# A change to a kernel

A Trainium2 kernel in Tile for eight cores. Each change is traced through the code before it is run; then its result is given, and at the end why.

## The inputs

From the reference program:

~~~python
D_MODEL = 1024
BATCH = 1
SEQ = 1024
DEPTH = 2
N_MIXERS = 4
GROUP_W = D_MODEL // N_MIXERS
CONV_K = 31
S5_CH = 16
S5_GROUPS = GROUP_W // S5_CH
S5_STATE = 64
SHORT_K = 3
DA_HEADS = 4
DA_VDIM = GROUP_W // DA_HEADS
DA_QKDIM = DA_VDIM // 2
ROT_DIM = DA_QKDIM // 4
ROPE_THETA = 500000.0
Q_BLOCK = 128
FFN_HIDDEN = -(-8 * D_MODEL // (3 * 256)) * 256
IN_CONF = 2 * GROUP_W
IN_S5 = GROUP_W
IN_SC = 3 * GROUP_W
IN_DA = 3 * GROUP_W
OFF_S5 = IN_CONF
OFF_SC = OFF_S5 + IN_S5
OFF_DA = OFF_SC + IN_SC
IN_TOTAL = OFF_DA + IN_DA
DEEPNORM_ALPHA = (2.0 * DEPTH) ** 0.25
DEEPNORM_BETA = (8.0 * DEPTH) ** -0.25
LN_EPS = 1e-5
kernel_name = "hybrid_parallel_mixer_encoder"
~~~

The reference program's inputs, by name, type and shape, before any split over the cores:

~~~text
x: bfloat16 [1, 1024, 1024]
w_in: bfloat16 [2, 1024, 2304]
w_out: bfloat16 [2, 1024, 1024]
conf_dw_w: bfloat16 [2, 31, 256]
conf_dw_b: bfloat16 [2, 256]
conf_ln_g: bfloat16 [2, 256]
conf_ln_b: bfloat16 [2, 256]
s5_a_re: bfloat16 [2, 2, 16, 64]
s5_a_im: bfloat16 [2, 2, 16, 64]
s5_log_step: bfloat16 [2, 2, 16]
s5_b_re: bfloat16 [2, 2, 16, 64, 16]
s5_b_im: bfloat16 [2, 2, 16, 64, 16]
s5_c_re: bfloat16 [2, 2, 16, 16, 64]
s5_c_im: bfloat16 [2, 2, 16, 16, 64]
s5_d: bfloat16 [2, 256]
s5_w_glu: bfloat16 [2, 256, 256]
s5_b_glu: bfloat16 [2, 256]
sc_conv_w: bfloat16 [2, 3, 256]
da_lq1: bfloat16 [2, 32]
da_lk1: bfloat16 [2, 32]
da_lq2: bfloat16 [2, 32]
da_lk2: bfloat16 [2, 32]
da_subln_g: bfloat16 [2, 64]
ln1_g: bfloat16 [2, 1024]
ln1_b: bfloat16 [2, 1024]
w_ffn1: bfloat16 [2, 1024, 2816]
w_ffn3: bfloat16 [2, 1024, 2816]
w_ffn2: bfloat16 [2, 2816, 1024]
ln2_g: bfloat16 [2, 1024]
ln2_b: bfloat16 [2, 1024]
~~~

## The kernel

This version passes the check below. Parts that the changes do not touch are left out, as marked.

~~~python
import math
from contextlib import nullcontext
import ml_dtypes
import numpy as np
import concourse.bass as bass
from concourse import mybir
from concourse.replica_groups import get_cc_xor_peer_info
A = mybir.AluOpType
F = mybir.ActivationFunctionType
X = mybir.AxisListType.X
BF = mybir.dt.bfloat16
F32 = mybir.dt.float32
DEPTH = 2
ALPHA = (2.0 * DEPTH) ** 0.25
EPS = 1e-5
GROUPS = [list(range(8))]
FCH = [(0, 512), (512, 512), (1024, 512), (1536, 512), (2048, 512), (2560, 256)]
C_ID, C_AL, C_PM, C_ON, C_EB, C_J31, C_J3, C_MK, C_END = 0, 128, 256, 384, 512, 752, 799, 830, 846
def input_shard_spec():
    return {}
def _const_table():
    t = np.zeros((128, C_END), np.float32)
# ... lines 23 to 42 left out
        pos = 8.0 * np.arange(128) + r
# ... lines 44 to 66 left out
def _body(tc, nc, ins, outs, pid, cst_d, rope_d, sb, sb2, ring, psb, pso, psa):
    class Pin:
        def __init__(self, eng):
            self.eng, self.on = eng, False
        def __getattr__(self, nm):
            f = getattr(self.eng, nm)
            def call(*a, **k):
                r = f(*a, **k)
                return tc.keep_in_program_order(r) if self.on and nm != "dma_start" else r
            return call
    V, S, G = Pin(nc.vector), Pin(nc.scalar), nc.gpsimd
    class PE:
        pin = False
        def matmul(self, *a, **k):
            r = nc.tensor.matmul(*a, **k)
            return tc.keep_in_program_order(r) if self.pin else r
        def transpose(self, *a, **k):
            r = nc.tensor.transpose(*a, **k)
            return tc.keep_in_program_order(r) if self.pin else r
    T = PE()
    def bank(shape, dt=F32):
        return psb.tile(shape, dt, name="bank", tag="bank")
    def bank_a(shape, dt=F32):
        return psa.tile(shape, dt, name="acc", tag="acc")
    def bank2(shape, dt=F32):
        return psb.tile(shape, dt, name="st", tag="st")
    wq = []
    def wdma(out, in_):
        d = nc.sync.dma_start(out=out, in_=in_)
        if len(wq) >= 2:
            tc.add_manual_dep(
                d.ins, wq[-2].ins.name,
                mybir.DependencyInfo(mybir.DependencyClass.Sync, mybir.DependencyReason.DATA),
                reason="pace",
            )
        wq.append(d)
    cst = sb.tile([128, C_END], BF, name="cst")
    S.dma_start(out=cst[:], in_=cst_d[:, :])
    xr = sb.tile([128, 1024], BF, name="xr", tag="xh")
# ... lines 106 to 109 left out
    ident = cst[:, C_ID:C_ID + 128]
# ... lines 111 to 114 left out
    def ebig(j):
        return cst[0:16, C_EB + (7 - j) * 16:C_EB + (7 - j) * 16 + 128]
    def load_wi(l):
        wi = sb.tile([128, 8, 2304], BF, name="wi", tag="wi")
        src = ins["w_in"][l].rearrange("(k p) e -> p k e", p=128)
        for c0, c1 in ((1792, 2048), (1536, 1792), (2048, 2304), (0, 256), (256, 512), (512, 768),
                       (768, 1024), (1024, 1280), (1280, 1536)):
            wdma(wi[:, :, c0:c1], src[:, :, c0:c1])
        return wi
    def load_wo(l):
        wg = sb.tile([128, 2, 256], BF, name="wg", tag="wg")
        wdma(wg[:], ins["s5_w_glu"][l].rearrange("(t p) e -> p t e", p=128))
        wo = sb.tile([128, 6, 1024], BF, name="wo", tag="wo")
        src = ins["w_out"][l, 0:768].rearrange("(t p) e -> p t e", p=128)
        for t in (0, 2, 4):
            wdma(wo[:, t:t + 2, :], src[:, t:t + 2, :])
        wod = sb.tile([64, 4, 1024], BF, name="wod", tag="wod")
        wdma(wod[:], ins["w_out"][l, 768:1024].rearrange("(h e) d -> e h d", h=4))
        return wg, wo, wod
    def load_chunk(l, f):
        o, w = FCH[f]
        w1 = ring.tile([128, 8, 512], BF, name="w1", tag="w1")
        w3 = ring.tile([128, 8, 512], BF, name="w3", tag="w3")
        w2 = ring.tile([128, 4, 1024], BF, name="w2", tag="w2")
        s1 = ins["w_ffn1"][l].rearrange("(k p) e -> p k e", p=128)
        s3 = ins["w_ffn3"][l].rearrange("(k p) e -> p k e", p=128)
        s2 = ins["w_ffn2"][l].rearrange("(j p) e -> p j e", p=128)
        for dst, src in ((w1, s1), (w3, s3)):
            for h in range(0, 8, 4):
                wdma(dst[:, h:h + 4, 0:w], src[:, h:h + 4, o:o + w])
        n = w // 128
        for h in range(0, n, 2):
            wdma(w2[:, h:h + 2, :], s2[:, o // 128 + h:o // 128 + h + 2, :])
        return w1, w3, w2
    wi0 = load_wi(0)
    rope = sb.tile([128, 256], F32, name="rope")
    S.dma_start(out=rope[:], in_=rope_d[bass.ds(pid, 1)].rearrange("o p c -> (o p) c"))
    an = sb.tile([8, 3, 128], BF, name="an")
    for i, nm in enumerate(("s5_a_re", "s5_a_im")):
        S.dma_start(out=an[:, i, 0:64], in_=ins[nm].rearrange("l d (t g) n -> g (l d t) n", t=2)[bass.ds(pid, 1)].rearrange("o a n -> (o a) n"))
    ls = sb.tile([8, 1], BF, name="ls")
    S.dma_start(out=ls[:], in_=ins["s5_log_step"].rearrange("l d (t g) -> g (l d t)", t=2)[bass.ds(pid, 1)].rearrange("o (a u) -> (o a) u", u=1))
    cn = sb.tile([16, 2, 8, 64], BF, name="cn", tag="r2")
    bn = sb.tile([64, 2, 8, 16], BF, name="bn")
# ... lines 159 to 162 left out
    cw = sb.tile([31, 2, 2, 16], BF, name="cw")
    sw = sb.tile([3, 2, 2, 16], BF, name="sw")
    for l in range(DEPTH):
        G.dma_start(out=cw[:, l], in_=ins["conf_dw_w"][l].rearrange("k (t g p) -> g k t p", t=2, g=8)[bass.ds(pid, 1)].rearrange("o k t p -> (o k) t p"))
        G.dma_start(out=sw[:, l], in_=ins["sc_conv_w"][l].rearrange("k (t g p) -> g k t p", t=2, g=8)[bass.ds(pid, 1)].rearrange("o k t p -> (o k) t p"))
    lq = sb.tile([1, 4, 64], BF, name="lq")
    for i, nm in enumerate(("da_lq1", "da_lq2", "da_lk1", "da_lk2")):
        G.dma_start(out=lq[:, i, :], in_=ins[nm].rearrange("l (o d) -> o (l d)", o=1))
    sd = sb.tile([16, 4], BF, name="sd")
    prow = sb.tile([128, 128], BF, name="prow")
    V.memset(prow[:], 0.0)
    onesf = sb.tile([128, 128], F32, name="onesf")
    V.memset(onesf[:], 1.0)
    ones1 = onesf[0:1, :]
    magic = sb.tile([128, 1], F32, name="magic")
    V.memset(magic[:], 12582912.0)
    nmagic = sb.tile([128, 1], F32, name="nmagic")
    V.memset(nmagic[:], -12582912.0)
    mhalf = sb.tile([128, 4], F32, name="mhalf")
    V.memset(mhalf[:], -0.5)
    vsrc = sb.tile([128, 8, 65], BF, name="vsrc")
    V.memset(vsrc[:], 1.0)
    qkd = sb.tile([128, 8, 192], BF, name="qkd")
    V.memset(qkd[64:128, :, :], 0.0)
    V.memset(qkd[64:65, :, 0:128], 1.0)
    Q = [sb.tile([128, 8, 64], BF, name=f"Q{c}") for c in range(2)]
    V.memset(Q[0][:], 0.0)
    V.memset(Q[1][:], 0.0)
    mt = sb.tile([128, 8, 65], BF, name="mt")
    V.memset(mt[:], 0.0)
    yc = sb.tile([128, 4, 128], BF, name="yc")
    ys = sb.tile([128, 4, 128], BF, name="ys")
    V.memset(yc[:], 0.0)
    V.memset(ys[:], 0.0)
    cio = sb.tile([128, 128], F32, name="cio")
    V.tensor_tensor_scan(cio[:], onesf[:], onesf[:], -1.0, op0=A.mult, op1=A.add)
    def load_small():
        nc.sync.dma_start(out=sd[:], in_=ins["s5_d"].rearrange("l (t g p) -> g p (l t)", t=2, g=8)[bass.ds(pid, 1)].rearrange("o p a -> (o p) a"))
        for i, nm in enumerate(("ln1_g", "ln1_b", "ln2_g", "ln2_b")):
            nc.sync.dma_start(out=prow[16 * i:16 * i + 16, :], in_=ins[nm].rearrange("l (k p) -> (l k) p", p=128))
        for i, nm in enumerate(("conf_dw_b", "conf_ln_g", "conf_ln_b", "s5_b_glu")):
            nc.sync.dma_start(out=prow[64 + 4 * i:68 + 4 * i, :], in_=ins[nm].rearrange("l (k p) -> (l k) p", p=128))
        nc.sync.dma_start(out=prow[80:82, 0:64], in_=ins["da_subln_g"][:, :])
    def transpose8(src, gcol=None, bcol=None):
# ... lines 207 to 209 left out
        dst = sb2.tile([128, 8, 128], BF, name="xT", tag="xT")
# ... lines 211 to 221 left out
    T.pin = V.on = S.on = True
    xT = transpose8(xr)
    def prep_rows(pbank):
        ptp = pbank([128, 128], BF)
        T.transpose(ptp[:], prow[:], ident)
        prt = sb.tile([128, 128], F32, name="prt")
        V.tensor_copy(prt[:], ptp[:])
        hbg = sb.tile([128, 4], F32, name="hbg")
        V.tensor_scalar(hbg[:], prt[:, 76:80], 0.5, None, op0=A.mult)
        subg = sb.tile([64, 2], F32, name="subg")
        for l in range(DEPTH):
            li = 0.8 - 0.6 * math.exp(-0.3 * l)
            V.tensor_scalar(subg[:, l:l + 1], prt[0:64, 80 + l:81 + l], 1.0 - li, None, op0=A.mult)
        return prt, hbg, subg
    def pt_(nm, shape, dt=F32):
        return sb.tile(shape, dt, name=nm, tag=nm)
    def tt(E, o, a, b, op):
        E.tensor_tensor(o, a, b, op=op)
    scratch = {}
    def new_scratch(E, *parts):
        scratch[E] = parts
    def cmul(orr, oi, ar, ai, br, bi, shape, E=None):
        E = E or V
        sz = int(np.prod(shape[1:]))
        def tv(i):
            v = scratch[E][i][:, 0:sz]
            if len(shape) == 3:
                return v.rearrange("p (a b) -> p a b", a=shape[1])
            if len(shape) == 4:
                return v.rearrange("p (a b c) -> p a b c", a=shape[1], b=shape[2])
            return v
# ... lines 253 to 258 left out
    MAGIC = 12582912.0
    def reduce_(out, k, x, tmp):
        G.tensor_scalar(k, x, 1.0 / (2 * math.pi), MAGIC, op0=A.mult, op1=A.add)
        G.tensor_scalar(k, k, MAGIC, None, op0=A.subtract)
        G.tensor_scalar(tmp, k, -6.28125, None, op0=A.mult)
        G.tensor_scalar(k, k, -0.0019353071795864769, None, op0=A.mult)
        G.tensor_tensor(out, tmp, x, op=A.add)
        G.tensor_tensor(out, out, k, op=A.add)
    class Prep:
        W = 8
        def __init__(self, pf):
            self.pf = pf
            self.ap = pt_("ap", [128, 3, 8])
            self.sc = pt_("sc", [128, 18, 8])
            self.r8 = pt_("r8", [128, 8])
        def mul(self, o, a, b):
            tt(V, o, a, b, A.mult)
        def first(self):
            mul, ap, r8 = self.mul, self.ap, self.r8
            V.tensor_copy(an[:, 0:2, 64:128], an[:, 0:2, 0:64])
            V.tensor_copy(an[:, 2, :], ls[:].broadcast_to([8, 128]))
            pa = self.pf[:, 0:24].rearrange("p (i w) -> p i w", i=3)
            for i in range(3):
                T.matmul(pa[:, i, :], lhsT=an[:, i, :], rhs=ident[0:8, 0:8], start=True, stop=True)
            V.tensor_copy(ap[:], pa)
# ... lines 284 to 302 left out
        def sines(self):
            rr, sn, sh = (self.sc[:, i, :] for i in range(4, 7))
            S.activation(sn, rr, F.Sin)
            S.activation(sh, rr, F.Sin, scale=0.5)
        def trig(self, l, pool, tag):
            d, r8 = P[l], self.r8
            ct, st = pt_("ct", [128, 4, 128]), pt_("st", [128, 4, 128])
            an_ = pool.tile([128, 4, 128], F32, name=tag, tag=tag)
            d["ct"], d["st"] = ct, st
            for a in range(4):
                if a == 2:
                    yield
                S.activation(st[:, a, :], cio[:], F.Copy, scale=r8[:, 4 * l + a:4 * l + a + 1])
            yield
            V.tensor_scalar(ct[:], st[:], 1.0 / (2 * math.pi), MAGIC, op0=A.mult, op1=A.add)
            V.tensor_scalar(ct[:], ct[:], MAGIC, None, op0=A.subtract)
            V.scalar_tensor_tensor(an_[:], ct[:], -6.28125, st[:], op0=A.mult, op1=A.add)
            V.scalar_tensor_tensor(an_[:], ct[:], -0.0019353071795864769, an_[:], op0=A.mult, op1=A.add)
            V.tensor_scalar(an_[:], an_[:], 3.1415925, -3.1415925, op0=A.min, op1=A.max)
            yield
            S.activation(st[:], an_[:], F.Sin)
            d["sin"] = S.activation(ct[:], an_[:], F.Sin, scale=0.5)
        def cosine(self, l):
            ct = P[l]["ct"]
            S.activation(ct[:], ct[:], F.Square)
            S.activation(ct[:], ct[:], F.Identity, bias=onesf[:, 0:1], scale=-2.0)
        def c_stack(self, pb):
            pcn = pb[0:64, 160:416].rearrange("p (i c) -> p i c", i=2)
            for i in range(2):
                for a in range(8):
                    T.matmul(pcn[:, i, a * 16:a * 16 + 16], lhsT=cn[:, i, a, :], rhs=ident[0:16, 0:16], start=True, stop=True)
            cc = pt_("cc", [128, 2, 8, 16])
            ccf = cc[:].rearrange("p i a q -> p i (a q)")
            S.copy(ccf[0:64], pcn)
            S.mul(ccf[64:128, 0], pcn[:, 1], -1.0)
            S.copy(ccf[64:128, 1], pcn[:, 0])
            self.cc = cc
        def b_stack(self):
            bs = pt_("bs", [128, 2, 8, 16])
            S.copy(bs[0:64], bn[:])
            S.copy(bs[64:128, 0], bn[:, 1])
            S.mul(bs[64:128, 1], bn[:, 0], -1.0)
            self.bs = bs
        def lam(self):
            le = self.le
            lam0 = pt_("lam0", [1, 2])
            for l in range(DEPTH):
                li = 0.8 - 0.6 * math.exp(-0.3 * l)
                V.scalar_tensor_tensor(lam0[:, l:l + 1], le[:, 1, 1, l:l + 1], -li, le[:, 1, 0, l:l + 1], op0=A.add, op1=A.subtract)
            self.lam0 = lam0
        def lam_row(self):
            lam0, pl = self.lam0, self.pf[:, 24:26]
            T.matmul(pl, lhsT=ones1, rhs=lam0[:], start=True, stop=True)
            nlam = pt_("nlam", [128, 2])
            V.tensor_copy(nlam[:], pl)
            for l in range(DEPTH):
                P[l]["nlam"] = nlam[:, l:l + 1]
        def abar(self):
# ... lines 361 to 376 left out
            PA = pt_("PA", [128, 2, 9, 8])
# ... lines 378 to 394 left out
        def powers(self):
            Ar, Ai = self.Ar, self.Ai
            cmul(Ar[:, 2, :], Ai[:, 2, :], Ar[:, 1, :], Ai[:, 1, :], Ar[:, 1, :], Ai[:, 1, :], [128, 8])
            for (o, s_, m, w) in ((3, 1, 2, 2), (5, 1, 4, 4)):
                shp = [128, w, 8]
                cmul(Ar[:, o:o + w, :], Ai[:, o:o + w, :], Ar[:, s_:s_ + w, :], Ai[:, s_:s_ + w, :],
                     Ar[:, m, :].unsqueeze(1).broadcast_to(shp), Ai[:, m, :].unsqueeze(1).broadcast_to(shp), shp)
        def b_bar(self):
            bs = self.bs
            bb = pt_("bb", [128, 2, 8, 16])
            shp = [128, 8, 16]
            cmul(bb[:, 0], bb[:, 1], bs[:, 0], bs[:, 1], self.fr.unsqueeze(2).broadcast_to(shp),
                 self.fi.unsqueeze(2).broadcast_to(shp), shp)
            bbb = pt_("bbb", [128, 8, 16], BF)
            S.copy(bbb[:], bb[:, 0])
            self.bb, self.bbb = bb, bbb
        def conv_a(self, l, pf):
            self.wts = []
            for (w, K, J, n0, o, nm) in ((cw, 31, C_J31, 47, 0, "MC"), (sw, 3, C_J3, 31, 94, "MS")):
                pw = pf[0:16, o:o + 2 * n0].rearrange("p (t n) -> p t n", t=2)
                for t in range(2):
                    T.matmul(pw[:, t, :], lhsT=w[:, l, t, :], rhs=cst[0:K, J:J + n0], start=True, stop=True)
                wts = pt_("wts" + nm, [16, 2, n0], BF)
                S.copy(wts[:], pw)
                self.wts.append(wts)
        def conv_b(self, l, pf):
            for (wts, nb, o, nm) in zip(self.wts, (40, 24), (0, 94), ("MC", "MS")):
                pws = pf[:, o:o + 2 * nb].rearrange("p (t n) -> p t n", t=2)
                for j in range(8):
                    T.matmul(pws, lhsT=ebig(j), rhs=wts[:, :, 7 - j:7 - j + nb], start=j == 0, stop=j == 7)
                wsb = pt_("wsb" + nm, [128, 2 * nb])
                S.copy(wsb[:], pws.rearrange("p t b -> p (t b)"))
                M = pt_(nm, [128, 2, nb, 16], BF)
                tt(G, M[:].rearrange("p t b q -> p (t b) q"), wsb[:].unsqueeze(2).broadcast_to([128, 2 * nb, 16]),
                   mask16.unsqueeze(1).broadcast_to([128, 2 * nb, 16]), A.mult)
                P[l][nm] = M
        def expand(self, l, which, dr, E):
            d = P[l]
            if which == "wt":
                if dr == 0:
                    d["wt"] = sb.tile([128, 2, 4, 8, 16], BF, name="wt", tag="wt")
# ... lines 436 to 450 left out
        def decay(self, l):
            rho = pt_("rho", [128, 4, 128])
            S.copy(rho[:], self.rho8[:, 4 * l:4 * l + 4].unsqueeze(2).broadcast_to([128, 4, 128]))
            V.memset(rho[:, :, 0:1], 0.0)
            P[l]["rho"] = rho
        def vec(self, l, Ew, Ev):
            self.cosine(l)
            self.decay(l)
            for which, E in (("wt", Ew), ("vv", Ev)):
                for dr in range(2):
                    self.expand(l, which, dr, E)
        def mat(self, l, pbank):
            d, bbb = P[l], self.bbb
            vv, wt = d["vv"], d["wt"]
            wri = pt_("wri", [128, 2, 4, 128], BF)
            for i in range(2):
                ptw = pbank([128, 4, 128], BF)
                for a in range(4):
                    T.transpose(ptw[:, a, :], wt[:, i, a].rearrange("p j q -> p (j q)"), ident)
                S.copy(wri[:, i], ptw[:])
            d["wri"] = wri
        def skip(self, l, pbank):
            d, bbb, vv = P[l], self.bbb, P[l]["vv"]
            kall = pt_("kall", [16, 2, 240], BF)
            pk = pbank([16, 2, 240])
            for t in range(2):
                vf = vv[:, 0, t].rearrange("p s q -> p (s q)")
                vb = vv[:, 0, 2 + t].rearrange("p s q -> p (s q)")
                T.matmul(pk[:, t, 0:128], lhsT=bbb[:, 4 * l + 2 + t, :], rhs=vb[:, 16:144], start=True, stop=False, skip_group_check=True)
                T.matmul(pk[:, t, 112:128], lhsT=bbb[:, 4 * l + t, :], rhs=vf[:, 0:16], start=False, stop=False, skip_group_check=True)
                T.matmul(pk[:, t, 128:240], lhsT=bbb[:, 4 * l + t, :], rhs=vf[:, 16:128], start=False, stop=True, skip_group_check=True)
            sdf = pt_("sdf", [16, 4])
            V.tensor_copy(sdf[:], sd[:])
            S.copy(kall[:], pk[:])
            for t in range(2):
                V.scalar_tensor_tensor(kall[:, t, 112:128], ident[0:16, 0:16], sdf[:, 2 * l + t:2 * l + t + 1], pk[:, t, 112:128],
                                       op0=A.mult, op1=A.add)
            self.kall = kall
        def toep(self, l, pbank):
            kall = self.kall
            pm = pbank([128, 2, 128])
            for j in range(8):
                T.matmul(pm[:], lhsT=ebig(j), rhs=kall[:, :, (7 - j) * 16:(7 - j) * 16 + 128], start=j == 0, stop=j == 7)
            mm = pt_("mm", [128, 2, 128], BF)
            S.copy(mm[:], pm[:])
            P[l]["mm"] = mm
    P = [{}, {}]
    def heat(n, after=None):
        with tc.issue_after(after.ins) if after is not None else nullcontext():
            ph = bank2([128, 512])
            for _ in range(n):
                T.matmul(ph[:], lhsT=ident, rhs=cst[:, 0:512], start=True, stop=True)
    def mm8(out, wi, c0, xT, w=128):
        for k in range(8):
            T.matmul(out, lhsT=wi[:, k, c0:c0 + w], rhs=xT[:, k, :], start=k == 0, stop=k == 7)
    def layernorm(acc):
        st6 = sb2.tile([128, 2, 6], F32, name="st6", tag="st6")
        for i in range(2):
            V.bn_stats(st6[:, i, :], acc[i][:])
        mv = sb2.tile([128, 4], F32, name="mv", tag="mv")
        V.bn_aggr(mv[:, 0:2], st6[:].rearrange("p a b -> p (a b)"))
        V.tensor_scalar(mv[:, 2:3], mv[:, 1:2], EPS, None, op0=A.add)
        G.tensor_tensor(mv[:, 3:4], mv[:, 2:3], mhalf[:, 0:1], op=A.pow)
        V.scalar_tensor_tensor(mv[:, 2:3], mv[:, 0:1], -1.0, mv[:, 3:4], op0=A.mult, op1=A.mult)
        return mv
    def normalize(acc, mv, dst):
        S.activation(dst[:, 0:512], acc[0][:], F.Identity, bias=mv[:, 2:3], scale=mv[:, 3:4])
        V.tensor_scalar(dst[:, 512:1024], acc[1][:], mv[:, 0:1], mv[:, 3:4], op0=A.subtract, op1=A.mult)
    def residual(xT_):
        acc = [psa.tile([128, 512], F32, name="acc", tag="acc") for _ in range(2)]
        for k in range(8):
            T.matmul(acc[k // 4][:, (k % 4) * 128:(k % 4) * 128 + 128], lhsT=xT_[:, k, :], rhs=alphaI,
                     start=k % 4 == 0, stop=False, skip_group_check=True)
        return acc
    class QKV:
        def __init__(self, l, wi, xT):
            self.wi, self.xT = wi, xT
            self.t1 = sb.tile([128, 4, 128], BF, name="t1", tag="sa1")
            self.t2 = sb.tile([128, 4, 128], BF, name="t2", tag="sa2")
            self.qsrc = sb.tile([64, 8, 192], BF, name="qsrc", tag="qsrc")
        def proj(self, h):
            pq = bank([128, 2, 128])
            for i in range(2):
                mm8(pq[:, i, :], self.wi, (1792, 1536)[h] + 128 * i, self.xT)
            hs = slice(2 * h, 2 * h + 2)
            shp = [128, 2, 128]
            V.tensor_tensor(self.t2[:, hs], pq[:], rope[:, 128:256].unsqueeze(1).broadcast_to(shp), op=A.mult)
            V.tensor_tensor(self.t1[:, hs], pq[:], rope[:, 0:128].unsqueeze(1).broadcast_to(shp), op=A.mult)
        def rot(self, h):
            pp = bank([128, 2, 128])
            hs = slice(2 * h, 2 * h + 2)
            T.matmul(pp[:], lhsT=perm, rhs=self.t2[:, hs], start=True, stop=False)
            T.matmul(pp[:], lhsT=ident, rhs=self.t1[:, hs], start=False, stop=True)
            q5 = self.qsrc[:].rearrange("p (t hh hf) c -> p t hh hf c", t=2, hh=2)
            for hh in range(2):
                src = pp[64 * hh:64 * hh + 64]
                if h == 0:
                    dst, src = q5[:, :, hh, :, 0:128], src.unsqueeze(2).broadcast_to([64, 2, 2, 128])
                else:
                    dst, src = q5[:, :, hh, :, 128:192], src.rearrange("p t (f c) -> p t f c", f=2)
# ... lines 551 to 554 left out
        def val(self):
            pv = bank2([128, 4, 64])
            for k in range(8):
                T.matmul(pv[:], lhsT=self.xT[:, k, :], rhs=self.wi[:, k, 2048:2304], start=k == 0, stop=k == 7)
            v4 = vsrc[:].rearrange("p (h f) c -> p h f c", f=2)
            S.copy(v4[:, :, :, 0:64], pv[:].unsqueeze(2).broadcast_to([128, 4, 2, 64]))
        def send(self):
            vd = sb.tile([128, 8, 65], BF, name="vd", tag="vd")
            with tc.collective(replica_groups=GROUPS, shared_outs=[qkd[0:64], vd[:]], sems=2) as cc:
                s1, s2 = cc.sems
                i1 = cc.remote_dma_broadcast_einops(qkd[0:64], self.qsrc[:], remote_sem=s1, rearrange="R p S c -> S p R c")
                i2 = cc.remote_dma_broadcast_einops(vd[:], vsrc[:], remote_sem=s2, rearrange="R p S c -> S p R c")
                cc.wait_inc(s1, i1, acquire=[qkd[0:64]])
                cc.wait_inc(s2, i2, acquire=[vd[:]])
            return vd
    class Z:
        def __init__(self, l, wi, xT):
            self.l, self.wi, self.xT = l, wi, xT
            self.pb = bank if l == 0 else bank2
            self.zsrc = sb.tile([128, 6, 128], BF, name="zsrc", tag="zsrc")
            self.bgt = sb.tile([128, 2, 128], BF, name="bgt", tag="bgt")
        def glu(self, i):
            if i == 0:
                self.pa = self.pb([128, 4, 128])
            for j in (2 * i, 2 * i + 1):
                mm8(self.pa[:, j, :], self.wi, j * 128, self.xT)
            if i == 1:
                tg = sb.tile([128, 2, 128], F32, name="tg", tag="sa3")
                self.tg = tg
                if self.l:
                    self.gate()
        def gate(self):
            tg = self.tg
            S.activation(tg[:], self.pa[:, 2:4, :], F.Tanh, scale=0.5)
            V.scalar_tensor_tensor(self.zsrc[:, 0:2, :], tg[:], 1.0, self.pa[:, 0:2, :], op0=A.add, op1=A.mult)
        def ub(self, i):
            if i == 0:
                self.pu = bank([128, 4, 128])
            for j in (2 * i, 2 * i + 1):
                mm8(self.pu[:, j, :], self.wi, 512 + j * 128, self.xT)
            S.copy((self.zsrc[:, 2:4, :], self.bgt[:])[i], self.pu[:, 2 * i:2 * i + 2, :])
        def cv(self, i):
            if i == 0:
                self.pc = self.pb([128, 4, 128])
                self.cgs = sb.tile([128, 2, 128], F32, name="cgs", tag="cgs")
            for j in (2 * i, 2 * i + 1):
                mm8(self.pc[:, j, :], self.wi, 1024 + j * 128, self.xT)
            if i == 0:
                self.cp = S.copy(self.cgs[:], self.pc[:, 0:2, :])
            else:
                V.tensor_tensor(self.zsrc[:, 4:6, :], self.cgs[:], self.pc[:, 2:4, :], op=A.mult)
        def send(self):
            zud = sb.tile([128, 6, 128], BF, name="zud", tag="zud")
            with tc.collective(replica_groups=GROUPS, shared_outs=[zud[:]], sems=1) as cc:
                (s3,) = cc.sems
                i3 = cc.remote_dma_broadcast_einops(zud[:], self.zsrc[:], remote_sem=s3, rearrange="R (S p) t c -> S (R p) t c",
                                                    sizes={"p": 16})
                cc.wait_inc(s3, i3, acquire=[zud[:]])
            return zud
    class Attn:
        def __init__(self, l, vd):
            self.l, self.vd = l, vd
            V.tensor_copy(Q[0][0:32], qkd[0:32, :, 128:192])
            V.tensor_copy(Q[1][32:64], qkd[32:64, :, 128:192])
            self.qf = [Q[c][:].rearrange("p r c -> p (r c)") for c in range(2)]
            self.nmx = sb.tile([128, 8, 2], F32, name="nmx", tag="nmx")
            self.pT = sb.tile([128, 2304], BF, name="pT", tag="pT")
            self.pos = {}
            self.ysrc = sb.tile([64, 8, 64], BF, name="ysrc", tag="zsrc")
        def sl(self, i):
            return i % 2, slice(i // 2 * 128, i // 2 * 128 + 128)
        def scores(self, i):
            c, qs = self.sl(i)
            for h in range(2):
                pS = psa.tile([128, 4, 128], F32, name="acc", tag="acc")
                T.matmul(pS[:], lhsT=self.qf[c][:, qs], rhs=qkd[:, 4 * h:4 * h + 4, 0:128], start=True, stop=True)
                V.tensor_reduce(self.nmx[:, i, h:h + 1], pS[:].rearrange("p a b -> p (a b)"), axis=X, op=A.max, negate=True)
            self.vl = V.tensor_tensor(mt[:, i, 64:65], self.nmx[:, i, 0:1], self.nmx[:, i, 1:2], op=A.min)
        def probs(self, i):
            c, qs = self.sl(i)
            if i % 4 == 0:
                pmo = pso.tile([128, 388], F32, name="po", tag="po")
                self.pos[i // 4] = (pmo[:, 0:260].rearrange("p (c q e) -> p c q e", c=2, q=2), pmo[:, 260:388])
            pmx = self.pos[i // 4][1]
            T.matmul(pmx[0:65, :], lhsT=mt[:, i, :], rhs=ident, start=True, stop=True)
            S.copy(self.qf[c][64:65, qs], pmx[64:65, :])
            o = (i % 2) * 1024
            pT = self.pT[:, o:o + 1024].rearrange("p (r q) -> p r q", r=8)
            for g in range(2):
                pST = bank2([128, 4, 128])
                for r in range(4):
                    T.matmul(pST[:, r, :], lhsT=qkd[:, 4 * g + r, 0:128], rhs=self.qf[c][:, qs], start=True, stop=True)
                S.activation(pT[:, 4 * g:4 * g + 4, :], pST[:], F.Exp, scale=32.0 ** -0.5)
        def values(self, i):
            c, qt = i % 2, i // 2
            o = (i % 2) * 1024
            pT = self.pT[:, o:o + 1024].rearrange("p (r q) -> p r q", r=8)
            for r in range(8):
                self.last = T.matmul(self.pos[i // 4][0][:, c, qt % 2, :], lhsT=pT[:, r, :], rhs=self.vd[:, r, :], start=r == 0, stop=r == 7)
        def epilogue(self, h):
            po, l = self.pos[h][0], self.l
            rz = sb.tile([128, 2, 2], F32, name="rz", tag=f"rz{h}")
            V.reciprocal(rz[:], po[:, :, :, 64])
            V.tensor_scalar(rz[:, 1, :], rz[:, 1, :], P[l]["nlam"], None, op0=A.mult)
            oo = sb.tile([128, 2, 2, 64], F32, name="oo", tag=f"sa{h}")
            V.tensor_tensor(oo[:], po[:, :, :, 0:64], rz[:].unsqueeze(3).broadcast_to([128, 2, 2, 64]), op=A.mult)
            V.tensor_tensor(oo[:, 0], oo[:, 0], oo[:, 1], op=A.add)
            ms = sb.tile([128, 2, 2], F32, name="ms", tag=f"ms{h}")
            V.tensor_tensor(oo[:, 1], oo[:, 0], oo[:, 0], op=A.mult)
            V.tensor_reduce(ms[:, 0, :], oo[:, 1], axis=X, op=A.add)
            V.tensor_scalar(ms[:, 0, :], ms[:, 0, :], 1.0 / 64.0, EPS, op0=A.mult, op1=A.add)
            G.tensor_tensor(ms[:, 1, :], ms[:, 0, :], mhalf[:, 0:2], op=A.pow)
            self.oo, self.ms = oo, ms
        def scale(self, h):
            on = sb.tile([128, 2, 64], BF, name="on", tag=f"on{h}")
            V.tensor_tensor(on[:], self.oo[:, 0], self.ms[:, 1, :].unsqueeze(2).broadcast_to([128, 2, 64]), op=A.mult)
            self.on = on
        def finish(self, h):
            pto = bank([64, 2, 128], BF)
            for qt in range(2):
                T.transpose(pto[:, qt, :], self.on[:, qt, :], ident)
            V.tensor_scalar(self.ysrc[:, 4 * h:4 * h + 4].rearrange("p a b -> p (a b)"), pto[:].rearrange("p a b -> p (a b)"),
                            subg[:, self.l:self.l + 1], None, op0=A.mult)
    class Chan:
        def __init__(self, l, zud):
            self.d, self.zud = P[l], zud
            self.msrc = sb.tile([128, 6, 128], BF, name="msrc", tag="qsrc")
        def s5_in(self):
            d, zud = self.d, self.zud
            pw1, pw2 = bank([128, 4, 128]), bank([128, 4, 128])
            for i, pw in enumerate((pw1, pw2)):
                for a in range(4):
                    u = zud[:, 2 + a % 2, :]
                    if a >= 2:
                        u = u[:, ::-1]
                    T.matmul(pw[:, a, :], lhsT=d["wri"][:, i, a, :], rhs=u, start=True, stop=True)
            r1 = sb.tile([128, 4, 128], F32, name="r1", tag="wt")
            r2 = sb.tile([128, 4, 128], F32, name="r2", tag="r2")
            V.tensor_tensor(r1[:], pw1[:], d["ct"][:], op=A.mult)
            S.copy(r2[:, 2:4], pw2[:, 2:4])
            for E, src, h in ((G, r2, slice(2, 4)), (V, pw2, slice(0, 2))):
                E.tensor_tensor(r2[:, h], src[:, h], d["st"][:, h], op=A.mult)
                E.tensor_tensor(r1[:, h], r1[:, h], r2[:, h], op=A.add)
            self.r1, self.r2 = r1, r2
        def s5_scan(self):
            d, r1, r2 = self.d, self.r1, self.r2
            for E, h in ((V, slice(0, 2)), (G, slice(2, 4))):
                fl = lambda t: t[:, h].rearrange("p a c -> p (a c)")
                V.tensor_tensor_scan(fl(r2), fl(d["rho"]), fl(r1), 0.0, op0=A.mult, op1=A.add)
                E.tensor_tensor(yc[:, h, 1:128], r2[:, h, 0:127], d["ct"][:, h, 0:127], op=A.mult)
                if E is G:
                    G.tensor_scalar(r2[:, h], r2[:, h], -1.0, None, op0=A.mult)
                    G.tensor_tensor(ys[:, h, 1:128], r2[:, h, 0:127], d["st"][:, h, 0:127], op=A.mult)
                else:
                    V.scalar_tensor_tensor(ys[:, h, 1:128], r2[:, h, 0:127], -1.0, d["st"][:, h, 0:127], op0=A.mult, op1=A.mult)
        def conv(self):
            d, zud, msrc = self.d, self.zud, self.msrc
            pcv = bank([128, 4, 128])
            for (o, M, nd, base) in ((0, d["MC"], 2, 0), (2, d["MS"], 1, 4)):
                for t in range(2):
                    order = [0] + [x for x in range(-nd, nd + 1) if x]
                    for ix, dl in enumerate(order):
                        lo, hi = max(0, -dl), 128 - max(0, dl)
                        s = (nd - dl) * 8
                        T.matmul(pcv[:, o + t, lo:hi], lhsT=M[:, t, s:s + 8, :].rearrange("p b q -> p (b q)"),
                                 rhs=zud[:, base + t, lo + dl:hi + dl], start=ix == 0, stop=ix == len(order) - 1,
                                 skip_group_check=True)
            S.copy(msrc[:, 0:2, :], pcv[:, 0:2, :])
            S.copy(msrc[:, 4:6, :], pcv[:, 2:4, :])
        def s5_out(self):
            d, zud, msrc = self.d, self.zud, self.msrc
            py = bank([128, 2, 128])
            for t in range(2):
                T.matmul(py[:, t, :], lhsT=d["mm"][:, t, :], rhs=zud[:, 2 + t, :], start=True, stop=False)
                for a in (t, 2 + t):
                    o = 16 if a < 2 else 0
                    for i, yy in enumerate((yc, ys)):
                        rhs = yy[:, a, :]
                        if a >= 2:
                            rhs = rhs[:, ::-1]
                        T.matmul(py[:, t, :], lhsT=d["vv"][:, i, a].rearrange("p s q -> p (s q)")[:, o:o + 128], rhs=rhs,
                                 start=False, stop=(a >= 2 and i == 1))
            y0 = sb.tile([128, 2, 128], F32, name="y0", tag="sa2")
            y1 = sb.tile([128, 2, 128], F32, name="y1", tag="sa3")
            S.activation(y0[:], py[:], F.Square)
            V.scalar_tensor_tensor(y1[:], y0[:], 1.0 / 0.044715, py[:], op0=A.add, op1=A.mult)
            S.activation(y1[:], y1[:], F.Tanh, scale=0.044715 * math.sqrt(2.0 / math.pi))
            V.scalar_tensor_tensor(msrc[:, 2:4, :], y1[:], 1.0, py[:], op0=A.add, op1=A.mult)
        def send(self):
            mdst = sb.tile([128, 6, 128], BF, name="mdst", tag="mdst")
            with tc.collective(replica_groups=GROUPS, shared_outs=[mdst[:]], sems=1) as cc:
                (s1,) = cc.sems
                i1 = cc.remote_dma_broadcast_einops(mdst[:], self.msrc[:], remote_sem=s1,
                                                    rearrange="R (S p) t c -> S (R p) t c", sizes={"p": 16})
                cc.wait_inc(s1, i1, acquire=[mdst[:]])
            return mdst
    class Own:
        def __init__(self, l, mdst, bgt, wog):
            self.l, self.mdst, self.bgt, self.wog = l, mdst, bgt, wog
        def first(self):
            l, mdst = self.l, self.mdst
            wg = self.wog[0]
            zc = sb.tile([128, 2, 128], BF, name="zc", tag="zc")
            for t in range(2):
                V.tensor_scalar(zc[:, t, :], mdst[:, t, :], prt[:, 64 + 2 * l + t:65 + 2 * l + t], None, op0=A.add)
            pmn = bank([128, 128])
            for t in range(2):
                T.matmul(pmn[:], lhsT=ones256, rhs=zc[:, t, :], start=t == 0, stop=t == 1)
            pgl = bank([128, 2, 128])
            for o in range(2):
                for t in range(2):
                    T.matmul(pgl[:, o, :], lhsT=wg[:, t, o * 128:o * 128 + 128], rhs=mdst[:, 2 + t, :], start=t == 0, stop=t == 1)
            xc = sb.tile([128, 2, 128], F32, name="xc", tag="xc")
            V.tensor_tensor(xc[:], zc[:], pmn[:].unsqueeze(1).broadcast_to([128, 2, 128]), op=A.subtract)
            sq = sb.tile([128, 2, 128], BF, name="sq", tag="sq")
            G.tensor_tensor(sq[:], xc[:], xc[:], op=A.mult)
            ycs = sb.tile([128, 2, 128], BF, name="ycs", tag="ycs")
            G.tensor_tensor(ycs[:], self.bgt[:], mdst[:, 4:6, :], op=A.mult)
            tgl = sb.tile([128, 2, 128], F32, name="tgl", tag="sa2")
            for o in range(2):
                S.activation(tgl[:, o, :], pgl[:, o, :], F.Tanh, bias=hbg[:, 2 * l + o:2 * l + o + 1], scale=0.25)
            self.xc, self.sq, self.tgl, self.ycs = xc, sq, tgl, ycs
        def second(self):
            tgl, mdst = self.tgl, self.mdst
            pvr = bank([128, 1])
            for t in range(2):
                T.matmul(pvr[:], lhsT=self.sq[:, t, :], rhs=ones256[:, 0:1], start=t == 0, stop=t == 1)
            rs = sb.tile([128, 2], F32, name="rs", tag="rs")
            V.tensor_scalar(rs[:, 0:1], pvr[:], EPS, None, op0=A.add)
            G.tensor_tensor(rs[:, 1:2], rs[:, 0:1], mhalf[:, 0:1], op=A.pow)
            dg = sb.tile([128, 128], F32, name="dg", tag="dg")
            G.tensor_scalar(dg[:], ident, rs[:, 1:2], None, op0=A.mult)
            G.tensor_scalar(tgl[:], tgl[:], 0.25, 0.25, op0=A.mult, op1=A.add)
            ybs = sb.tile([128, 2, 128], BF, name="ybs", tag="ybs")
            G.tensor_tensor(ybs[:], tgl[:], mdst[:, 2:4, :], op=A.mult)
            self.dg, self.ybs = dg, ybs
        def third(self):
            l, xc = self.l, self.xc
            prs = bank([128, 128])
            T.matmul(prs[:], lhsT=onesf[:], rhs=self.dg[:], start=True, stop=True)
            V.tensor_tensor(xc[:], xc[:], prs[:].unsqueeze(1).broadcast_to([128, 2, 128]), op=A.mult)
            ta = sb.tile([128, 2, 128], F32, name="ta", tag="sa3")
            for t in range(2):
                g_, b_ = prt[:, 68 + 2 * l + t:69 + 2 * l + t], prt[:, 72 + 2 * l + t:73 + 2 * l + t]
                V.tensor_scalar(xc[:, t, :], xc[:, t, :], g_, b_, op0=A.mult, op1=A.add)
            preload(F.Silu, S.activation(ta[:], xc[:], F.Tanh, scale=0.5))
            V.tensor_scalar(ta[:], ta[:], 0.5, 0.5, op0=A.mult, op1=A.add)
            yas = sb.tile([128, 2, 128], BF, name="yas", tag="yas")
            V.tensor_tensor(yas[:], ta[:], xc[:], op=A.mult)
            self.yas = yas
        def project(self, acc, yy, ko):
            for t in range(2):
                for h in range(2):
                    T.matmul(acc[h][:], lhsT=yy[:, t, :], rhs=self.wog[1][:, ko + t, h * 512:h * 512 + 512], start=False, stop=False,
                             skip_group_check=True)
    warm = sb.tile([1, 2], F32, name="warm")
    def preload(func, after):
        with tc.issue_after(after.ins):
            S.activation(warm[:, 1:2], onesf[0:1, 0:1], func)
    chunks = {}
    wog = wi1 = None
    for l in range(DEPTH):
        wi = wi0 if l == 0 else wi1
        T.pin = l == 0
        qk, z = QKV(l, wi, xT), Z(l, wi, xT)
        bgt = z.bgt
        if l == 0:
            pf = pso.tile([128, 512], F32, name="po", tag="po")
            pg = pso.tile([128, 512], F32, name="po", tag="po")
            cv2 = sb.tile([128, 2, 256], F32, name="cv2", tag="r2")
            new_scratch(V, cv2[:, 0], cv2[:, 1], *(sb.tile([128, 256], F32, name=t, tag=t)[:] for t in ("xc", "yas")))
            new_scratch(G, *(sb2.tile([128, 288], F32, name=t, tag=t)[:] for t in ("sa", "hT") for _ in range(2)))
            prep = Prep(pf)
            qk.proj(0)
            prep.first()
            sec = prep.second()
            next(sec)
            qk.rot(0)
            for _ in sec:
                pass
            qk.proj(1)
            trig = prep.trig(0, sb, "xh")
            next(trig)
            qk.rot(1)
            next(trig)
            prep.lam()
            ab = prep.abar()
            next(ab)
            prep.sines()
            qk.val()
            vd = qk.send()
            prep.lam_row()
            z.glu(0)
            prep.conv_a(0, pg)
            next(trig)
            z.glu(1)
            prep.b_stack()
            next(trig, None)
            at = Attn(l, vd)
# ... lines 854 to 856 left out
            at.scores(1)
            V.on = False
            at.probs(0)
            with tc.issue_after(at.vl.ins):
                next(ab)
                z.gate()
            prep.conv_b(0, pg)
            z.ub(1)
            load_small()
# ... lines 866 to 870 left out
            at.probs(1)
            at.values(0)
            with tc.issue_after(at.vl.ins):
                for _ in ab:
                    pass
                prep.powers()
            z.cv(0)
            prep.c_stack(pg)
            at.scores(3)
            at.probs(2)
            at.values(1)
            z.cv(1)
            zud = z.send()
            ch = Chan(l, zud)
            with tc.issue_after(at.vl.ins):
                prep.b_bar()
            prep.cosine(0)
            prep.expand(0, "vv", 0, G)
            at.scores(4)
            at.probs(3)
            at.values(2)
            with tc.issue_after(at.vl.ins):
                prep.expand(0, "wt", 0, V)
            prep.expand(0, "vv", 1, G)
            at.scores(5)
            at.probs(4)
            at.values(3)
            with tc.issue_after(at.vl.ins):
                prep.expand(0, "wt", 1, V)
            prep.decay(0)
            ch.conv()
            at.scores(6)
            at.epilogue(0)
            at.probs(5)
            at.values(4)
            prep.mat(0, bank)
            at.scores(7)
            at.scale(0)
            at.probs(6)
            at.values(5)
            prt, hbg, subg = prep_rows(bank)
            at.finish(0)
            ch.s5_in()
            prep.skip(0, bank)
            at.probs(7)
            at.values(6)
            prep.toep(0, bank)
            ch.s5_scan()
            at.values(7)
            V.on = S.on = False
            with tc.high_priority():
                at.epilogue(1)
                at.scale(1)
            ch.s5_out()
            mdst = ch.send()
            ow = Own(l, mdst, bgt, wog)
            ow.first()
        else:
            for h in range(2):
                qk.proj(h)
            qk.rot(0)
            qk.val()
            qk.rot(1)
            vd = qk.send()
            for f in (z.glu, z.ub, z.cv):
                for i in range(2):
                    f(i)
            preload(F.Exp, z.cp)
            zud = z.send()
            fin_t = sb.tile([128, 10, 1024], BF, name="wi", tag="wi")
            for i, nm in enumerate(("ln2_g", "ln2_b")):
                nc.sync.dma_start(out=fin_t[:, 8 + i, :], in_=ins[nm][l].partition_broadcast(128))
            at, ch = Attn(l, vd), Chan(l, zud)
            T.pin = True
            at.scores(0)
# ... lines 946 to 948 left out
            at.probs(1)
            at.values(0)
            ch.s5_in()
            at.scores(3)
            at.probs(2)
            at.values(1)
            ch.conv()
            ch.s5_scan()
            at.scores(4)
            at.probs(3)
            at.values(2)
            at.scores(5)
            at.probs(4)
            at.values(3)
            at.epilogue(0)
            at.scale(0)
            ch.s5_out()
            at.scores(6)
            at.probs(5)
            at.values(4)
            mdst = ch.send()
            at.scores(7)
            at.probs(6)
            at.values(5)
            at.finish(0)
            at.probs(7)
            at.values(6)
            ow = Own(l, mdst, bgt, wog)
            ow.first()
            at.values(7)
            with tc.high_priority():
                at.epilogue(1)
                at.scale(1)
        acc = residual(xT)
        ow.project(acc, ow.ycs, 4)
        heat(4)
        at.finish(1)
        ow.second()
        ydst = sb.tile([64, 8, 64], BF, name="ydst", tag="ydst")
# ... lines 988 to 993 left out
        heat(4)
        ow.project(acc, ow.yas, 0)
        wod = wog[2]
        ydv = ydst[:].rearrange("p (h f) c -> p h (f c)", f=2)
# ... lines 998 to 1001 left out
        T.pin = False
        heat(6, lm)
        mv = layernorm(acc)
        xh = sb.tile([128, 1024], BF, name="xh", tag="xh")
# ... lines 1006 to 1009 left out
        def up(f):
            o, w = FCH[f]
            w1, w3, _ = chunks[l, f]
            n = w // 128
            p1, p3 = bank2([128, 4, 128]), bank([128, 4, 128])
            for (pp_, ww) in ((p1, w1), (p3, w3)):
                for j in range(n):
                    for k in range(8):
                        T.matmul(pp_[:, j, :], lhsT=ww[:, k, j * 128:j * 128 + 128], rhs=xT[:, k, :], start=k == 0, stop=k == 7)
            sa = sb2.tile([128, 4, 128], BF, name="sa", tag="sa")
            silus.append(S.activation(sa[:, 0:n, :], p1[:, 0:n, :], F.Silu))
            hT = sb2.tile([128, 4, 128], BF, name="hT", tag="hT")
            hts.append(V.tensor_tensor(hT[:, 0:n, :], sa[:, 0:n, :], p3[:, 0:n, :], op=A.mult))
            return hT
        def down(f, hT):
            o, w = FCH[f]
            w2 = chunks.pop((l, f))[2]
            n = w // 128
            last = f == len(FCH) - 1
            for (h, j) in ([(h, j) for h in range(2) for j in range(n)] if last else
                           [(h, j) for j in range(n) for h in range(2)]):
                lm = T.matmul(acc[h][:], lhsT=hT[:, j, :], rhs=w2[:, j, h * 512:h * 512 + 512], start=False,
                              stop=last and j == n - 1, skip_group_check=True)
            if last and l == 0:
                heat(6, lm)
        silus, hts = [], []
        hh_ = up(0)
        acc = residual(xT)
        for f in range(len(FCH)):
            nx = up(f + 1) if f + 1 < len(FCH) else None
            down(f, hh_)
            hh_ = nx
            if f + 3 < len(FCH):
                chunks[l, f + 3] = load_chunk(l, f + 3)
            elif l == 0:
                chunks[1, f - 3] = load_chunk(1, f - 3)
            if l == 1 and f == 1:
                G.memset(fin_t[:, 0:8, :], 0.0)
            if l == 0 and f == 1:
                for c in range(2):
                    V.memset(Q[c][64:65], 0.0)
                ctmp = sb.tile([128, 4, 288], F32, name="ctmp", tag="pT")
                new_scratch(V, *(ctmp[:, i] for i in range(4)))
                with tc.issue_after(silus[-1].ins), tc.issue_after(hts[-1].ins):
                    list(prep.trig(1, sb, "xh"))
                    prep.vec(1, V, V)
            if l == 0 and f == 3:
                pf = bank([128, 512])
                prep.conv_a(1, pf)
                prep.conv_b(1, pf)
                prep.mat(1, bank)
                prep.skip(1, bank)
                prep.toep(1, bank)
        mv = layernorm(acc)
        if l == 0:
            xh = sb.tile([128, 1024], BF, name="xh", tag="xh")
            normalize(acc, mv, xh)
            xT = transpose8(xh, 32 + l * 8, 48 + l * 8)
        else:
            xf = ring.tile([128, 1024], F32, name="w1", tag="w1")
            fin = sb.tile([128, 1024], BF, name="xh", tag="xh")
            for i in range(2):
                cs_ = slice(i * 512, i * 512 + 512)
                V.scalar_tensor_tensor(xf[:, cs_], acc[i][:], mv[:, 0:1], fin_t[:, 8, cs_], op0=A.subtract, op1=A.mult)
            for i in range(2):
# ... lines 1075 to 1095 left out
~~~

## The check

Each version is built for the chip and then run in the instruction-level simulator with its race detector on. The run must end, and the outputs must be finite and agree with the reference within bounds. A version can fail by a data race, a semaphore race, a deadlock, NaN or inf, wrong values, a read of memory that it has not written, or a refusal by the build. The simulator fills memory that was never written with NaN and refuses most reads of bytes that still belong to an earlier tile. Tile gives a tile its slot at its first write; tiles of one tag take their slots in the order in which the code first writes them, while other ready work may be reordered; a deadlock over slots is found when the kernel is built.

## Change 1, to the kernel above

~~~diff
--- before.py
+++ after.py
@@ -900,27 +900,26 @@
             prep.decay(0)
             ch.conv()
             at.scores(6)
-            at.epilogue(0)
             at.probs(5)
             at.values(4)
             prep.mat(0, bank)
             at.scores(7)
-            at.scale(0)
+            ch.s5_in()
             at.probs(6)
             at.values(5)
-            prt, hbg, subg = prep_rows(bank)
-            at.finish(0)
-            ch.s5_in()
-            prep.skip(0, bank)
+            ch.s5_scan()
             at.probs(7)
             at.values(6)
+            prep.skip(0, bank)
+            at.values(7)
+            at.epilogue(0)
+            prt, hbg, subg = prep_rows(bank)
             prep.toep(0, bank)
-            ch.s5_scan()
-            at.values(7)
             V.on = S.on = False
             with tc.high_priority():
                 at.epilogue(1)
-                at.scale(1)
+            at.scale(0)
+            at.scale(1)
             ch.s5_out()
             mdst = ch.send()
             ow = Own(l, mdst, bgt, wog)
@@ -1045,15 +1044,17 @@
                 chunks[1, f - 3] = load_chunk(1, f - 3)
             if l == 1 and f == 1:
                 G.memset(fin_t[:, 0:8, :], 0.0)
-            if l == 0 and f == 1:
+            if l == 0 and f == 0:
                 for c in range(2):
                     V.memset(Q[c][64:65], 0.0)
                 ctmp = sb.tile([128, 4, 288], F32, name="ctmp", tag="pT")
-                new_scratch(V, *(ctmp[:, i] for i in range(4)))
+                new_scratch(G, *(ctmp[:, i] for i in range(4)))
+                cv2 = sb.tile([128, 2, 256], F32, name="cv2", tag="r2")
+                new_scratch(V, cv2[:, 0], cv2[:, 1], *(sb.tile([128, 256], F32, name=t, tag=t)[:] for t in ("xc", "yas")))
                 with tc.issue_after(silus[-1].ins), tc.issue_after(hts[-1].ins):
                     list(prep.trig(1, sb, "xh"))
-                    prep.vec(1, V, V)
-            if l == 0 and f == 3:
+                    prep.vec(1, V, G)
+            if l == 0 and f == 4:
                 pf = bank([128, 512])
                 prep.conv_a(1, pf)
                 prep.conv_b(1, pf)
~~~

### Trace

1. The diff, in order.
 - Hunk 1a: `at.epilogue(0)` leaves its place after `at.scores(6)`. Touches tags `rz0`, `sa0`, `ms0` and the PSUM tile `po` of half 0.
 - Hunk 1b: `at.scale(0)` leaves its place after `at.scores(7)`; `ch.s5_in()` moves there (two `bank` tiles, tags `wt`, `r2`).
 - Hunk 1c: `prep_rows(bank)` and `at.finish(0)` leave their place; `ch.s5_scan()` moves up before `at.probs(7)`.
 - Hunk 1d: after `at.values(6)` come `prep.skip`, `at.values(7)`, `at.epilogue(0)`, `prep_rows`, `prep.toep`.
 - Hunk 1e: after `at.epilogue(1)` come `at.scale(0)` and `at.scale(1)`, both outside high priority.
 - Hunk 2a: the layer 1 preparation moves from `f == 1` to `f == 0`. G scratch becomes `ctmp` (tag `pT`), V scratch becomes `cv2` (tag `r2`) plus `xc` and `yas`. `vec(1, V, V)` becomes `vec(1, V, G)`.
 - Hunk 2b: the matrix part moves from `f == 3` to `f == 4`.

2. Does `po` of half 0 survive until the later `epilogue(0)`? Tag `po` is written by `pf`, `pg`, the tile made at `i == 0`, and the tile made at `i == 4`. No further `po` tile is created in layer 0 after `probs(4)`. Half 0 holds four accumulated regions from `values(0..3)`, and nothing later in layer 0 writes that tile: `probs(5..7)` write `self.pos[1][1]`. The data is intact when `epilogue(0)` reads it.

3. Does `s5_in` have its inputs at the new place? `d["wri"]` is written in `prep.mat(0, bank)`, now two calls earlier. `ct` and `st` come from `trig` and `cosine(0)`, earlier. `r1` takes tag `wt`, whose last reader is the transposes in `mat`, already issued. `r2` takes tag `r2` after `cv2`, whose users in `expand(0, "wt", ...)` come earlier in code. No later-coded instruction is needed to free either slot.

4. Can the pinned queues deadlock? TensorE order is now mat, scores(7), s5_in, probs(6), values(5), probs(7), values(6), skip, values(7), prep_rows, toep. `pw1` and `pw2` are freed by VectorE multiplies and one ScalarE copy coded in `s5_in` itself. VectorE scans of half `2:4` wait for GpSimd adds on `r1`, and those wait for that ScalarE copy and the VectorE multiply before them. `probs(7)` needs `vl` of `scores(7)`, which is coded ahead of `s5_in`. `pk` is freed by the copy and `scalar_tensor_tensor` of `skip`, ahead of `prep_rows`. Each of these waits points backwards, so no cycle appears among them.

5. Are `prt, hbg, subg` bound before use? `ow.first()` reads `prt` and `hbg`, and `finish(1)` reads `subg`; all follow `prep_rows`. `prow` is loaded by `load_small()` much earlier. This closes.

6. What does `scale(0)` read? `epilogue` ends with `self.oo, self.ms = oo, ms`. The new order is epilogue(0), epilogue(1), scale(0), scale(1). At `scale(0)`, `self.oo` is the tile of tag `sa1` and `self.ms` that of `ms1`, so `on0` receives half 1's normalised values. Half 0's `oo` from tag `sa0` is read by no later scale. Then `scale(1)` rebinds `self.on` to `on1`. By itself this would give wrong values for query tiles 0 and 1, if `on0` were used.

7. Who uses `on0`, and who writes `ysrc[:, 0:4]`? `finish(h)` writes `self.ysrc[:, 4 * h:4 * h + 4]` and is the only printed writer of `ysrc`. Its calls in the passing layer 0 are `at.finish(0)` in the mixer block and the shared `at.finish(1)` after `heat(4)`. The hunk removes the first and adds none. Layer 1 keeps its own `at.finish(0)` in the else branch, so the shared tail does not serve as the caller for half 0 there.
 In layer 0 only `finish(1)` runs: it writes `ysrc[:, 4:8]`, elements 256 to 511 of each partition row, bytes 512 to 1023. Bytes 0 to 511 on partitions 0 to 63 are never written as `ysrc`.

8. Are those bytes read? `ydst` is `[64, 8, 64]`, the shape of `ysrc`, and is allocated straight after `at.finish(1)`; the send itself is within lines 988 to 993, left out. `ydv` then views all of `ydst` as four heads for `wod`. Without `ysrc` as the full source, the eight-slot broadcast would have nothing to deliver, so the read of all eight slots follows from the shapes, though its line is not printed. The unchanged left-out lines cannot be inspected for another writer.
 What lies there? `ysrc` uses `tag="zsrc"`, shared with `zsrc` `[128, 6, 128]` bf16. If the pool gives that tag one slot, bytes 0 to 511 are the old `zsrc[:, 0:2, :]`; with another slot they are unwritten. Either way the read is of bytes that the `ysrc` tile has not written, before any value comparison.

9. Hunk 2a, spaces: `ctmp` is 4*288*4 = 4608 bytes, and `pT` is 2304*2 = 4608 bytes. `cv2` is 2048 bytes, the size of `r2`. `xc` and `yas` scratches of 1024 bytes already existed under these tags. No growth.

10. Hunk 2a, lifetimes: `xc` and `yas` of layer 0 are last read in `third` and `project(acc, ow.yas, 0)`, before the loop. `vv`, `ct` and `st` of layer 0 are last read in `s5_out` and `s5_scan`. At `f == 0`, `silus[-1]` and `hts[-1]` come from `up(1)`, so both exist. The tag `xh` was last read by the transpose before the loop. GpSimd gets `vv` expansion with SBUF scratch, the same V/G split by 256 and 288 elements as in layer 0; the body of `expand` is partly left out.

11. Hunk 2b: `mat(1)`, `skip(1)` and `toep(1)` read `wt`, `vv` and `sd`, all prepared at `f == 0` or earlier. `f == 4` occurs once (six chunks, f = 0..5), before layer 1 begins. The `bank` tiles rotate with `up`'s `p3`; each has its reader coded in the same block. This closes.

12. Weighing. The lost `at.finish(0)` is certain on every schedule: half of `ysrc` has no writer in layer 0, and the exchange of `ysrc` meets it first. The swapped `self.oo` in `scale(0)` is also a fault, but its result `on0` reaches no reader, so it cannot show itself first. The forecast is a refused read of bytes still belonging to `zsrc`, or never written, when layer 0 sends `ysrc`.

Verdict before the run: it reads memory that it has not written, or goes out of bounds (chance of passing: 3 in 100).

### Result

The version read memory that it had not written, or went out of bounds.

~~~text
concourse.bass_interp.WorkerFailure: Worker process crashed during simulation: 2 (exit code 1), 3 (exit code 1), 5 (exit code 1), 7 (exit code 1), 8 (exit code 1)
Worker 2 raised RuntimeError: Attempt to read data for sbuf tensor ysrc_391 (id: 63) accessed memory that's potentially conflicting with
- zsrc_201 (line 574, id: 36)
(The other workers' errors are in this exception's `raised`, and on stderr.)
~~~

## Trying a fix

Step 7 found it: ysrc_391 (id 63) lacks finish(0)'s half in layer 0, so its read meets zsrc_201 (line 574, id 36). A repair must restore that call after prep_rows; for step 6, it can put scale(0) before epilogue(1) rebinds self.oo and self.ms.

~~~diff
--- before.py
+++ after.py
@@ -915,9 +915,10 @@
             at.epilogue(0)
             prt, hbg, subg = prep_rows(bank)
+            at.scale(0)
             prep.toep(0, bank)
+            at.finish(0)
             V.on = S.on = False
             with tc.high_priority():
                 at.epilogue(1)
-            at.scale(0)
             at.scale(1)
             ch.s5_out()
~~~

Both halves of ysrc are now written, each from its own oo and ms, and subg is bound before finish(0). The pinned transposes of finish(0) wait for scale(0), which waits for the GpSimd pow of epilogue(0); all of that is coded earlier, and no tile is added. The remaining risk is a fault hidden behind the first one, in the preparation moved to f == 0 and f == 4, where lines of expand are not printed. Chance of passing: 85 in 100.

The patched version passed the check.

The run confirms the restored call and the `scale(0)` placement together, in the simulator and not on a chip; neither line was tested alone. The patch cures both faults and gives up the change's late `scale(0)`. "no tile is added" is false: `finish(0)` makes a `pto` from `bank`. `self.oo`, `self.ms` and `self.on` still hold one half at a time, so keying them by `h` would keep one half from overwriting the other, though it would not bring back a lost call.

## Why change 1 failed

The deciding rule is the check's: most reads of bytes that still belong to an earlier tile are refused, and `ysrc` shares `tag="zsrc"`. Before the change, `at.scale(0)` and `at.finish(0)` both stood ahead of `epilogue(1)` and `scale(1)`, so half 0's `oo`, `ms` and `on` were read before half 1 rebound them.

A chip would be harmed too: by the code, old `zsrc` data would stand in for half of the attention output in layer 0.

The trace in hindsight. The forecast was right, and step 7 decided it. Step 8 left open whether the bytes were old `zsrc` data or never written; the message settles old `zsrc`. Step 8's "straight after `at.finish(1)`" is inexact, since `ow.second()` stands between that call and `ydst`, which changes nothing in the argument. The swapped `self.oo` of step 6 is by the code a second fault hidden by the first; no run showed it alone, and the patched version removes it by calling `scale(0)` before `epilogue(1)`. Step 8 rested on the left-out exchange lines, step 10 partly on `expand` and on the left-out transposition of `xh`. Beyond showing that the version was built, the message does not test the closings of steps 2 to 5 and 9 to 11; the patched version, which keeps those moves, agrees with them in the simulator.

To carry over. When calls that each fill one half of a tile are reordered, check that every half still has its call before the whole tile is read, and that state kept on the object between the calls is not overwritten by the other half before it is read.
